# A change to a kernel

A Trainium2 kernel in raw Bass. Each change is traced through the code before it is run; then its result is given, and at the end why.

## The inputs

From the reference program:

~~~python
D_MODEL = 1024
BATCH = 1
SEQ = 1024
DEPTH = 1
DEC_BATCH = 1
DEC_SEQ = 32
PAST_LEN = 1024
CHUNK = 64
N_META = 16
HEAD_DIM = 64
FOX_HEADS = 8
SB_HEADS = 8
FOX_WIDTH = FOX_HEADS * HEAD_DIM
SB_WIDTH = SB_HEADS * HEAD_DIM
Q_BLOCK = 128
NORM_EPS = 1e-6
MASK_VALUE = -1e30
PEER_HEADS = 8
PEER_N_KEYS = 128
PEER_N_EXPERTS = PEER_N_KEYS * PEER_N_KEYS
PEER_DK = 256
PEER_HALF = PEER_DK // 2
PEER_TOPK = 16
PEER_BLOCK = 256
IN_SIZES = (FOX_WIDTH, FOX_WIDTH, FOX_WIDTH, FOX_HEADS, SB_WIDTH, SB_WIDTH, SB_WIDTH, D_MODEL, D_MODEL)
IN_WIDTH = sum(IN_SIZES)
SPLIT_POINTS = tuple(int(s) for s in np.cumsum(IN_SIZES)[:-1])
kernel_name = "gated_fox_stickbreak_peer_stream_step"
_drawn_inputs = setup_inputs
def setup_inputs(seed: int = 0) -> dict:
    key = jax.random.key(seed)
    ks = jax.random.split(key, 24)
    nrm = lambda k, shape, s=1.0: jax.random.normal(k, shape, jnp.float32) * s
    cache_len = N_META + PAST_LEN
    return {
        "x_prompt": nrm(ks[0], (BATCH, SEQ, D_MODEL)),
        "x_sample": nrm(ks[1], (DEC_BATCH, DEC_SEQ, D_MODEL)),
        "cache_fox_k": nrm(ks[2], (DEPTH, DEC_BATCH, cache_len, FOX_HEADS, HEAD_DIM)),
        "cache_fox_v": nrm(ks[3], (DEPTH, DEC_BATCH, cache_len, FOX_HEADS, HEAD_DIM)),
        "cache_fox_logf": jax.nn.log_sigmoid(2.0 + nrm(ks[4], (DEPTH, DEC_BATCH, cache_len, FOX_HEADS), 0.5)),
        "cache_sb_k": nrm(ks[5], (DEPTH, DEC_BATCH, cache_len, SB_HEADS, HEAD_DIM)),
        "cache_sb_v": nrm(ks[6], (DEPTH, DEC_BATCH, cache_len, SB_HEADS, HEAD_DIM)),
        "meta_tokens": nrm(ks[7], (N_META, D_MODEL)),
        "norm_mix": 1.0 + nrm(ks[8], (DEPTH, D_MODEL), 0.02),
        "w_in": nrm(ks[9], (DEPTH, D_MODEL, IN_WIDTH), D_MODEL ** -0.5),
        "b_forget": 2.0 + nrm(ks[10], (DEPTH, FOX_HEADS), 0.1),
        "fox_q_norm": 1.0 + nrm(ks[11], (DEPTH, HEAD_DIM), 0.02),
        "fox_k_norm": 1.0 + nrm(ks[12], (DEPTH, HEAD_DIM), 0.02),
        "w_o_fox": nrm(ks[13], (DEPTH, FOX_WIDTH, D_MODEL), FOX_WIDTH ** -0.5),
        "w_o_sb": nrm(ks[14], (DEPTH, SB_WIDTH, D_MODEL), SB_WIDTH ** -0.5),
        "w_out": nrm(ks[15], (DEPTH, D_MODEL, D_MODEL), D_MODEL ** -0.5),
        "norm_ffn": 1.0 + nrm(ks[16], (DEPTH, D_MODEL), 0.02),
        "w_peer_q": nrm(ks[17], (DEPTH, D_MODEL, PEER_HEADS * PEER_DK), D_MODEL ** -0.5),
        "peer_sub_keys_1": nrm(ks[18], (DEPTH, PEER_N_KEYS, PEER_HALF), PEER_HALF ** -0.5),
        "peer_sub_keys_2": nrm(ks[19], (DEPTH, PEER_N_KEYS, PEER_HALF), PEER_HALF ** -0.5),
        "expert_u": nrm(ks[20], (DEPTH, PEER_N_EXPERTS, D_MODEL), D_MODEL ** -0.5),
        "expert_v": nrm(ks[21], (DEPTH, PEER_N_EXPERTS, D_MODEL), PEER_HEADS ** -0.5),
    }
def setup_inputs(seed=0):
    import zlib
    import numpy as np
    out = dict(_drawn_inputs(seed))
    spreads = {}
    factors = {'cache_fox_logf': 74.27,
     'norm_mix': 2.693,
     'fox_q_norm': 5.33,
     'fox_k_norm': 3.129,
     'norm_ffn': 4.852}
    for name, (base, spread) in spreads.items():
        noise = np.random.default_rng([zlib.crc32(name.encode()), seed]).standard_normal(out[name].shape)
        drawn = base * np.exp(spread * noise) if base else spread * noise
        out[name] = __import__('jax').numpy.asarray(drawn.astype(out[name].dtype))
    for name, factor in factors.items():
        out[name] = (out[name] * factor).astype(out[name].dtype)
    return out
~~~

## The kernel

This version passes the check below. Parts that the changes do not touch are left out, as marked.

~~~python
from contextlib import ExitStack
import concourse.bass as bass
from concourse import mybir
F32 = mybir.dt.float32
F32R = mybir.dt.float32r
BF16 = mybir.dt.bfloat16
U32 = mybir.dt.uint32
ALU = mybir.AluOpType
ACT = mybir.ActivationFunctionType
AX = mybir.AxisListType
P = 128
D = 1024
KD = D // P
HEADS = 8
DH = 64
WID = HEADS * DH
META = 16
NP = META + 1024
NS = 32
PAST = META + 1024
KS = PAST + NS
# ... lines 22 to 27 stand in the diff
BANK = 512
START = 1
NK = 128
TOPK = 16
PAIRS = HEADS // 2
PW = 2 * DH
LOT = 4
# ... lines 35 to 56 stand in the diff
    for which, r0, n, at in parts:
        eng.dma_start(dests[which][at:at + n, :], src[r0:r0 + n, :]).then_inc(sem, 16)
    return 16 * len(parts)
class Chain:
    def __init__(self, eng, sem, base=0):
        self.eng, self.sem, self.base, self.n = eng, sem, base, 0
    def __call__(self, ins):
        self.n += 1
        ins.then_inc(self.sem, 1)
        self.eng.wait_ge(self.sem, self.base + self.n)
QK = (0, 1, 3, 4)
# ... lines 68 to 77 stand in the diff
        self.staged, self.normed, self.turned = {}, {}, {}
        self.s_stored, self.t_stored = {}, {}
        self.all_staged, self.all_turned, self.all_normed, self.all_s, self.all_t = [], [], [], [], []
        staged = normed = turned = 0
        slots, banks = [0] * 4, [0] * NT
        for g, tiles in enumerate(NEW):
# ... lines 84 to 102 left out
            self.all_turned.append(turned)
            self.all_normed.append(normed)
            self.all_s.append(list(slots))
            self.all_t.append(list(banks))
# ... lines 107 to 116 stand in the diff
    return [blocks[i:i + 4] for i in range(0, len(blocks), 4)]
class Plan:
    def __init__(self):
        self.units, self.pairs, self.cks = [], [], []
        self.first, self.end, self.first_pair = [], [], []
        for g, subs in enumerate(WAVES):
# ... lines 123 to 147 left out
        self.turns, at = [], 0
        for u in self.units:
            groups = turn_groups(u[5])
            self.turns.append([(at + i, b) for i, b in enumerate(groups)])
            at += len(groups)
        last = lambda xs, i: max(n for n, u in enumerate(self.units) if u[xs] == i)
        self.pair_last = [last(1, i) for i in range(len(self.pairs))]
# ... lines 155 to 169 stand in the diff
                done += w
# ... lines 171 to 179 stand in the diff
        return j % LOT == 0 or (j % LOT == 1 and j // LOT % 2 == 1)
def merge_steps(tiles):
    steps = [("outputs",), ("y", 0), ("y", 1), ("merged",), ("h", 0), ("h", 1), ("norm",), ("turned",)]
    picks = [(hp, ti) for hp in range(PAIRS) for ti in range(len(tiles))]
    for h in range(HEADS):
        ready = [x for x in picks[:1] if x[0] < h // 2]
        steps.append(("queries", h, ready[0] if ready else None))
        picks = picks[len(ready):]
    steps += [("halves", x) for x in picks]
# ... lines 189 to 198 stand in the diff
    cq = keep["cq"]
    ident, ident_b, masks, iota16 = consts["ident"], consts["ident_b"], consts["masks"], consts["iota16"]
    slots = ALL_SLOTS
    dve_slots = [sum(plan.on_dve(i) for i in range(k)) for k in range(slots + 1)]
    pe_slots = [k - n for k, n in enumerate(dve_slots)]
    with ExitStack() as ctx:
        sb = lambda n, s, d=F32: ctx.enter_context(nc.sbuf_tensor(n, s, d))
        sem = lambda n: ctx.enter_context(nc.semaphore(n))
        uv = [sb(f"uv{i}", [P, 2, D]) for i in range(NU)]
        nr = [sb(f"nr{i}", [P, D]) for i in range(3)]
        held = [sb(f"held{i}", [P, D]) for i in range(2)]
        diag = [sb(f"diag{i}", [P, P]) for i in range(ND)]
        rows_u = sb("rows_u", [P, 4, NK], U32)
        gw = sb("gw", [P, 4, NK])
# ... lines 213 to 217 left out
        rows_pk = sb("rows_pk", [P, NK // 4], U32)
        gw_pk = sb("gw_pk", [P, NK // 4])
        sel = sb("sel", [P, NS])
# ... lines 221 to 229 left out
        at = [0]
# ... lines 231 to 241 left out
        at[0] = ARENA - KINDS * (KS + 10 * PW + 2 * P)
# ... lines 243 to 245 left out
        at[0] = 0
        kt = [[kt0[k], carve(KS)] for k in range(KINDS)]
        vt = [[vt0[k], carve(10, PW)] for k in range(KINDS)]
# ... lines 249 to 253 left out
        at[0] = 0
        wring = [carve(CW) for _ in range(NW)]
        gates_at = at[0]
        gate = [carve(KINDS, D) for _ in range(2)]
# ... lines 258 to 260 left out
        xh = [carve(D) for _ in range(2)]
# ... lines 262 to 264 left out
        rest = [carve(4, NK) for _ in range(2)]
# ... lines 266 to 273 left out
        xt, xr = ot, xh
        at[0] = gates_at
# ... lines 276 to 282 left out
        at[0] = merged_at
        lt = carve(1 + META + 2 * P)[0:HEADS]
        ct = carve(1 + META + 2 * P)[0:HEADS]
        at[0] = project_end
# ... lines 287 to 289 left out
        ls, cs = carve(KS)[0:HEADS], carve(KS)[0:HEADS]
# ... lines 291 to 294 left out
        pv = ctx.enter_context(nc.psum_tensor("pv", [P, D], F32))
        pb = ctx.enter_context(nc.psum_tensor("pb", [P, 6, BANK], F32))
# ... lines 297 to 300 left out
        xt_in, xg_ready = sem("xt_in"), sem("xg_ready")
        xr_in = [sem(f"xr_in{i}") for i in range(2)]
# ... lines 303 to 319 left out
        turned, turned_out = sem("turned_b"), sem("turned_b_out")
        summed_up, o_out = sem("summed_up"), sem("o_out")
        gates_in = [sem(f"gates_in{i}") for i in range(2)]
        x_in = [sem(f"x_in_m{i}") for i in range(2)]
# ... lines 324 to 327 left out
        y_ready, merged = sem("y_ready"), sem("merged")
# ... lines 329 to 332 left out
        h_stored = sem("h_stored")
# ... lines 334 to 339 left out
        uv_in = [sem(f"uv_in{i}") for i in range(NU)]
        dotted, gelu, weighted = sem("dotted"), sem("gelu"), sem("weighted")
# ... lines 342 to 359 stand in the diff
            return PAIRS * plan.tiles[g][0]
        def tiles_to(g):
            return sum(len(x) for x in NEW[:g])
        def chunk_no(g, c):
            return g * (2 * COLS + CHUNKS) + c
        def wait_chunk_used(eng, n):
            g, c = divmod(n, 2 * COLS + CHUNKS)
            used = g * (COLS + 4)
            if c < 2 * COLS:
                if c % 2:
                    eng.wait_ge(proj_ready, proj.staged[g, c // 2, len(NEW[g]) - 1])
# ... lines 371 to 374 left out
            first, nt = plan.tiles[g][0], len(plan.tiles[g])
# ... lines 376 to 379 left out
            elif c < 4:
                eng.wait_ge(y_ready, 2 * first + (c // 2 + 1) * nt)
            else:
                eng.wait_ge(h_ready, 2 * first + (c // 2 - 1) * nt)
        with nc.Block() as block:
            @block.sync
            def _(sp):
                def load_pair(i):
                    g, sub, hp = plan.pairs[i]
# ... lines 389 to 405 stand in the diff
                            here(kt[k][b][:, 0:PAST], key_past[rows, :])
                            here(kt[k][b][:, PAST:KS], key[rows, NP:T])
                            here(vt[k][b][:, 0:8, :], v_past[META:PAST, rows].rearrange("(j p) n -> p j n", p=P))
                            here(vt[k][b][0:META, 8, :], v_past[0:META, rows])
                            here(vt[k][b][0:NS, 9, :], v_s[:, rows])
                def load_ck(i):
                    g, sub, h = plan.cks[i]
# ... lines 413 to 419 stand in the diff
                    wait_chunk_used(sp, n - NW)
                    sp.dma_start(wring[n % NW], io["w_stream"][c]).then_inc(chunk_in[n % NW], 16)
                def load_half(g, c):
                    n = chunk_no(g, c)
                    if n >= NW:
                        wait_chunk_used(sp, n - NW)
# ... lines 426 to 450 stand in the diff
                        sp.dma_start(dram["c_s"], cs).then_inc(c_stored, 16)
                def project(g):
                    if not g:
                        sp.dma_start(g_mix[:], io["norm_mix"]).then_inc(small_in, 16)
                        sp.dma_start(gam[:, 0, :], io["fox_q_norm"].partition_broadcast(P)).then_inc(small_in, 16)
                        sp.dma_start(gam[:, 1, :], io["fox_k_norm"].partition_broadcast(P)).then_inc(small_in, 16)
                        sp.dma_start(bf[:], io["b_forget"].partition_broadcast(P)).then_inc(small_in, 16)
                        sp.dma_start(wff[:], io["w_ff"].rearrange("(k p) n -> p k n", p=P)).then_inc(small_in, 16)
                        sp.dma_start(ls[:, 0:PAST], io["cache_logf_t"]).then_inc(small_in, 16)
# ... lines 460 to 465 stand in the diff
                    for c in range(COLS):
                        for n in (2 * c + NW, 2 * c + 1 + NW):
# ... lines 468 to 485 left out
                for g, tiles in enumerate(plan.tiles):
# ... lines 487 to 493 left out
                    sp.wait_ge(o_out, plan.end[g])
                    for c in range(NW):
# ... lines 496 to 523 stand in the diff
                    if k >= NU:
                        if plan.on_dve(k - NU):
                            pool.wait_ge(summed, dve_slots[k - NU + 1])
                        else:
                            pool.wait_ge(valued, pe_slots[k - NU + 1])
                    pool.indirect_dma_start(out=uv[k % NU][:].rearrange("p a n -> p (a n)"), out_offset=None,
                                            in_=io["expert_uv"][:, :],
                                            in_offset=bass.IndirectOffsetOnAxis(ap=slot_index(k), axis=0)
                                            ).then_inc(uv_in[k % NU], 16)
# ... lines 533 to 560 stand in the diff
            def _(pe):
                def scores(n):
# ... lines 563 to 567 left out
                    for m, c0, c1 in plan.pieces[n]:
                        if m >= 3:
                            kind, count = plan.taken[m - 3]
                            pe.wait_ge(piece_taken[kind], count)
                        masked = c1 > diag_at
                        mm = nc.tensor.matmul(pb[0:r, m % 3, 0:c1 - c0], qt[k][pair % 2][half, tj * P:tj * P + r],
                                              kt[k][pair % 2][half, c0:c1], start=True, stop=not masked)
                        if masked:
                            m0 = max(diag_at, c0)
                            mm = nc.tensor.matmul(pb[0:r, m % 3, m0 - c0:c1 - c0], ident_b[:, 0:r],
                                                  masks[:, k, m0 - diag_at:c1 - diag_at], start=False, stop=True)
                        mm.then_inc(scored, 1)
                def turn(n, group):
# ... lines 581 to 587 left out
                    for j, (slot, c0, w) in enumerate(blocks):
                        mm = nc.tensor.transpose(pb[0:w, 3 + i % 2, j * P:j * P + r], prob[k][plan.kind_no[n] % 2][0:r, c0:c0 + w],
                                                 ident[0:r, 0:r])
                    mm.then_inc(turned, 1)
                def values(n):
# ... lines 593 to 598 left out
                    for j, (slot, c0, w) in enumerate(blocks):
                        mm = nc.tensor.matmul(po[0:r], probt[n % 2][0:w, slot, 0:r],
                                              vt[k][pair % 2][0:w, slot, hh * DH:(hh + 1) * DH],
                                              start=j == 0, stop=j == len(blocks) - 1)
                    mm.then_inc(summed_up, 1)
                def background(b):
                    t = tile_of(b * LOT)
                    for k in range(b * LOT, (b + 1) * LOT):
# ... lines 607 to 614 stand in the diff
                        for c in range(2):
                            mm = nc.tensor.matmul(pv[:, c * BANK:(c + 1) * BANK], diag[n % ND][:],
                                                  uv[k % NU][:, 1, c * BANK:(c + 1) * BANK], start=n == first, stop=n == last)
                        mm.then_inc(valued, 1)
                def fold():
# ... lines 620 to 626 stand in the diff
                        if b:
                            background(b - 1)
                def attend(g):
                    n0, units = plan.first[g], plan.end[g] - plan.first[g]
# ... lines 631 to 640 left out
                def merge(g):
# ... lines 642 to 750 left out
                def project(g):
# ... lines 752 to 758 left out
                    def column_half(c, half):
# ... lines 760 to 762 left out
                        for ti, t in enumerate(tiles):
# ... lines 764 to 769 left out
                            if half:
                                mm.then_inc(proj_ready, 1)
                        if half == 0:
                            mm.then_inc(chunk_used, 1)
                    def turn_column(c, ti):
# ... lines 775 to 781 left out
                        for f in range(4):
                            mm = nc.tensor.transpose(pt[:, f * P:f * P + r], stage[proj.slot(c, ti)][0:r, f * P:(f + 1) * P], ident[0:r, 0:r])
                        mm.then_inc(col_turned, 1)
                    def turn_logs():
                        pe.wait_ge(logf_ready, g + 1)
                        for ti, t in enumerate(tiles):
                            r = rows_of(t)
                            mm = nc.tensor.transpose(pf[0:HEADS, ti * P:ti * P + r], logf[0:r, ti, :], ident[0:r, 0:r])
                        mm.then_inc(lt_ready, 1)
                    def turn_sums():
# ... lines 792 to 798 stand in the diff
                        pe.wait_ge(s_used, banks_before(g))
                        pe.wait_ge(q_out, wave_heads(g))
# ... lines 801 to 814 left out
                for g in range(len(WAVES)):
# ... lines 816 to 820 left out
                    attend(g)
                    merge(g)
# ... lines 823 to 829 stand in the diff
                def magnitudes(n):
# ... lines 831 to 834 left out
                    if i >= 2:
                        before = plan.unit_of[1, i - 2]
                        act.wait_ge(turned, plan.turns[before][-1][0] + 1)
                        act.wait_ge(exponent, i - 1)
                    z, mag = prob[1][i % 2], low[i % 2]
                    for m, c0, c1 in plan.pieces[n]:
                        act.wait_ge(scored, m + 1)
                        nc.scalar.activation(z[0:r, c0:c1], pb[0:r, m % 3, 0:c1 - c0], ACT.Copy)
                        nc.scalar.activation(mag[0:r, c0:c1], pb[0:r, m % 3, 0:c1 - c0], ACT.Abs).then_inc(piece_taken[1], 1)
# ... lines 844 to 978 left out
                def project(g):
# ... lines 980 to 988 left out
                    def store_column(c):
                        for ti, t in enumerate(tiles):
                            r, sem = rows_of(t), s_stored[proj.slot(c, ti)]
                            row = stage[proj.slot(c, ti)]
                            if c == 1:
                                act.wait_ge(normed, proj.normed[g, c, ti])
                                store_rows(act, (io["fk_p"], io["fk_s"]), row, t, sem)
                            elif c in (2, 4, 5):
                                act.wait_ge(staged, proj.staged[g, c, ti])
                                store_rows(act, {2: (io["fv_p"], io["fv_s"]), 4: (io["sk_p"], io["sk_s"]), 5: (io["sv_p"], io["sv_s"])}[c],
# ... lines 999 to 1005 stand in the diff
                            act.wait_ge(col_turned_out, n + 1)
                            for r0, w, at in positions(t):
                                act.dma_start(dram[SCRATCH[c]][:, at:at + w].rearrange("(g p) t -> p g t", p=P),
                                              tst[n % NT].rearrange("p (g t) -> p g t", g=4)[:, :, r0:r0 + w]).then_inc(t_stored[n % NT], 16)
                    def take_column(c, ti):
                        r, slot = rows_of(tiles[ti]), proj.slot(c, ti)
                        act.wait_ge(proj_ready, proj.staged[g, c, ti])
                        if c >= 2:
                            if c - 2 in QK:
                                act.wait_ge(col_turned, proj.turned[g, c - 2, ti] + 1)
# ... lines 1016 to 1080 left out
            def _(dve):
# ... lines 1082 to 1116 left out
                def dot(b):
                    row = normed_row(tile_of(b * LOT))
                    for k in range(b * LOT, (b + 1) * LOT):
                        dve.wait_ge(uv_in[k % NU], 16 * (k // NU + 1))
                        u = uv[k % NU][:, 0, :]
                        nc.vector.tensor_tensor_reduce(out=u, in0=u, in1=row[:], scale=1.0, scalar=0.0, op0=ALU.mult, op1=ALU.add,
                                                       accum_out=dots[b % 2][:, k % LOT:k % LOT + 1]).then_inc(dotted, 1)
                def weigh(b):
# ... lines 1125 to 1127 left out
                    if b >= 2:
                        dve.wait_ge(diag_made, pe_slots[(b - 1) * LOT])
# ... lines 1130 to 1136 stand in the diff
                            continue
# ... lines 1138 to 1163 stand in the diff
                        weigh(b)
                def attend(g):
                    n0, units = plan.first[g], plan.end[g] - plan.first[g]
# ... lines 1167 to 1174 left out
                def top16(values, scores, left, index):
                    rows = range(len(values))
                    first = [mark(nc.vector.max(values[i][:, 0:8], scores[i])) for i in rows]
                    taken = []
                    for i in rows:
                        dve.wait_ge(picked, first[i])
# ... lines 1181 to 1201 left out
                def pick_experts(t, ti, part):
# ... lines 1203 to 1224 left out
                    else:
# ... lines 1226 to 1233 left out
                        dve.wait_ge(picked, last)
                        last = mark(nc.vector.reciprocal(sm[0:r, 1], sm[0:r, 0]))
                        dve.wait_ge(picked, last)
                        last = mark(nc.vector.tensor_tensor(gw[0:r, t % 4].rearrange("p (h k) -> p h k", h=HEADS), ex[0:r],
                                                            sm[0:r, 1].unsqueeze(2).to_broadcast([r, HEADS, TOPK]), ALU.mult))
                        dve.wait_ge(picked, last)
                        dve.sem_inc(named, 1)
                def numbers(r, i):
                    grid = [r, HEADS, TOPK, TOPK]
                    last = mark(nc.vector.tensor_tensor(hit[0:r], caf[0:r, i].unsqueeze(3).to_broadcast(grid),
                                                        iota16[0:r].unsqueeze(1).unsqueeze(1).to_broadcast(grid), ALU.is_equal))
                    dve.wait_ge(picked, last)
                    last = mark(nc.vector.tensor_tensor(hit[0:r], hit[0:r], idf[0:r, i].unsqueeze(2).to_broadcast(grid), ALU.mult))
                    dve.wait_ge(picked, last)
                    last = mark(nc.vector.tensor_reduce(picked_e[0:r, i], hit[0:r], AX.X, ALU.add))
                    dve.wait_ge(picked, last)
                def merge(g):
                    tiles = plan.tiles[g]
                    def merge_rows(c):
# ... lines 1253 to 1259 stand in the diff
                                if k == 0:
                                    ins.then_inc(dve_step, 1)
                                    step.n += 1
                            step(ins)
                            nc.vector.tensor_tensor(gate[ti][0:r, 0, cols], gate[ti][0:r, 0, cols], gate[ti][0:r, 1, cols],
                                                    ALU.add).then_inc(merged, 1)
                    def add_rows(c):
# ... lines 1267 to 1273 stand in the diff
                        dve.wait_ge(g_in, 16 * (g + 1))
                        for ti, t in enumerate(tiles):
                            r = query_rows(t)
                            dve.wait_ge(h_sq, t + 1)
                            nc.vector.tensor_scalar(st[0:r, 1:2], st[0:r, 0:1], 1.0 / D, EPS, ALU.mult, ALU.add).then_inc(h_ms, 1)
# ... lines 1279 to 1281 left out
                            nc.vector.tensor_tensor(nr[t % 3][0:r], nr[t % 3][0:r], g_row[0:r], ALU.mult).then_inc(nr_ready, 1)
                    for s, name in enumerate(merge_steps(tiles)):
# ... lines 1284 to 1291 left out
                        elif name[0] == "halves":
                            pick_halves(g, *name[1])
                        elif name[0] == "experts":
# ... lines 1295 to 1300 stand in the diff
                    def head_norms(c):
                        for ti, t in enumerate(tiles):
                            r = rows_of(t)
                            row = stage[proj.slot(c, ti)][0:r]
# ... lines 1305 to 1307 left out
                            nc.vector.tensor_scalar(hs[0:r, ti, 0, :], hs[0:r, ti, 0, :], 1.0 / DH, EPS, ALU.mult, ALU.add).then_inc(hms, 1)
                        for ti, t in enumerate(tiles):
# ... lines 1310 to 1314 left out
                            nc.vector.tensor_tensor(by_head, by_head, gam[0:r, c, :].unsqueeze(1).to_broadcast([r, HEADS, DH]),
                                                    ALU.mult).then_inc(normed, 1)
# ... lines 1317 to 1378 left out
                for g in range(len(WAVES)):
                    project(g)
                    attend(g)
                    merge(g)
# ... lines 1383 to 1389 stand in the diff
        with nc.Block() as block:
            @block.gpsimd
# ... lines 1392 to 1404 left out
def build(nc, io):
    dram = {
# ... lines 1407 to 1409 left out
    dram = {n: nc.dram_tensor(f"scratch_{n}", list(s), F32, kind="Internal").ap() for n, s in dram.items()}
# ... lines 1411 to 1430 left out
def kernel(**inputs):
    import numpy as np
# ... lines 1433 to 1439 stand in the diff
    blocks = lambda m, w: m.reshape(m.shape[0] // P, P, m.shape[1] // w, w)
    wo = [blocks(a[n][0], BANK).transpose(2, 1, 0, 3).reshape(2, P, CW) for n in ("w_o_fox", "w_o_sb")]
    wout = blocks(a["w_out"][0], BANK).reshape(2, 4, P, 2, BANK).transpose(3, 0, 2, 1, 4).reshape(4, P, CW)
# ... lines 1443 to 1457 left out
    io = {n: nc.dram_tensor(n, list(v.shape), mybir.dt.from_np(v.dtype), kind="ExternalInput").ap() for n, v in arrays.items()}
    for n, shape, _ in OUTPUTS:
        io[n] = nc.dram_tensor(f"out_{n}", list(shape), F32, kind="ExternalOutput").ap()
# ... lines 1461 to 1463 left out
~~~

## The check

Each version is built for the chip and then run in the instruction-level simulator with its race detector on. The run must end, and the outputs must be finite and agree with the reference within bounds. A version can fail by a data race, a semaphore race, a deadlock, NaN or inf, wrong values, a read of memory that it has not written, or a refusal by the build. The simulator fills memory that was never written with NaN and refuses most reads of bytes that still belong to an earlier tile.

## Change 1, to the kernel above

~~~diff
--- before.py
+++ after.py
@@ -22,6 +22,7 @@
 T = NP + NS
 TILES = -(-T // P)
 LAST = T - (TILES - 1) * P
+SAMPLES = 1
 EPS = 1e-6
 MASK = -1e30
 KINDS = 2
@@ -35,22 +36,26 @@
 NU = 10
 ND = 4
 LOTS = NK // LOT
-WAVES = (((0,),), ((1, 2),), ((3, 4),), ((5, 6),), ((7,), (8,)))
+WAVES = (((0,), (1,)), ((2, 3),), ((4, 5),), ((6, 7),), ((8,),))
 CHUNKS = 16
 NW = 3
 CW = 4 * BANK
 ARENA = 22640
 def rows_of(t):
-    return P if t < TILES - 1 else LAST
+    return P if t != SAMPLES else LAST
+def prompt_no(t):
+    return t if t < SAMPLES else t - 1
+def first_row(t):
+    return t * P if t <= SAMPLES else (t - 1) * P + LAST
 def query_rows(t):
-    return P if t < TILES - 1 else NS
+    return P if t != SAMPLES else NS
 def row_parts(t):
-    if t < TILES - 1:
-        return [(0, 0, P, META + t * P)]
+    if t != SAMPLES:
+        return [(0, 0, P, META + prompt_no(t) * P)]
     return [(1, 0, NS, 0), (0, NS, META, 0)]
 def positions(t):
-    if t < TILES - 1:
-        return [(0, P, META + t * P)]
+    if t != SAMPLES:
+        return [(0, P, META + prompt_no(t) * P)]
     return [(0, NS, NP), (NS, META, 0)]
 def store_rows(eng, dests, src, t, sem):
     parts = row_parts(t)
@@ -68,10 +73,10 @@
 COLS = 10
 NT = 4
 SCRATCH = ("q_fox", "k_fox", None, "q_sb", "k_sb")
-NEW = [tuple(t for sub in subs for t in sub) for subs in WAVES[:-1]] + [(TILES - 2,)]
-NEW[0] = (0, TILES - 1)
-SHARE = {"project": 1.9, "attend": 0.56, "outputs": 0.8, "y": 1.5, "merged": 0.8, "h": 1.5, "norm": 0.8, "turned": 0.8,
-         "queries": 1.0, "halves": 1.0, "experts": 0.8}
+NEW = [sum(subs, ()) for subs in WAVES]
+SHARE = {"project": 1.4, "attend": 0.8, "outputs": 0.7, "y": 1.3, "merged": 0.7, "h": 1.3, "norm": 0.7, "turned": 0.7,
+         "queries": 0.9, "halves": 0.9, "experts": 0.75}
+LATE = ("turned", "queries", "halves", "experts")
 ON_VECTOR = {"project": 4, "y": 4, "h": 4, "outputs": 2, "merged": 2, "norm": 2, "turned": 2, "queries": 2, "halves": 0, "experts": 0}
 class Projections:
     def __init__(self):
@@ -107,10 +112,10 @@
     def slot(self, c, ti):
         return c % 2 * 2 + ti
 def keys_of(t):
-    return META + (t + 1) * P if t < TILES - 1 else KS
+    return META + (prompt_no(t) + 1) * P if t != SAMPLES else KS
 def key_blocks(t):
-    if t < TILES - 1:
-        return [(j, META + j * P, P) for j in range(t + 1)] + [(8, 0, META)]
+    if t != SAMPLES:
+        return [(j, META + j * P, P) for j in range(prompt_no(t) + 1)] + [(8, 0, META)]
     return [(j, META + j * P, P) for j in range(8)] + [(8, 0, META), (9, PAST, NS)]
 def turn_groups(t):
     blocks = key_blocks(t)
@@ -155,15 +160,17 @@
         self.ck_last = [max(n for n, u in enumerate(self.units) if u[2] == i and u[-1] == 0) for i in range(len(self.cks))]
         self.pair_loaded, total = [], [0, 0]
         for i, (g, sub, hp) in enumerate(self.pairs):
-            total[i % 2] += 16 * (12 if sub[0] == TILES - 1 else 8)
+            total[i % 2] += 16 * (12 if sub[0] == SAMPLES else 8)
             self.pair_loaded.append(total[i % 2])
         self.tiles = [sum(subs, ()) for subs in WAVES]
         self.lots, self.kind_of = {}, {}
         for g in range(1, len(WAVES)):
             steps = [(("project", g, c), "project", SHARE["project"] * len(NEW[g]) / 2) for c in range(COLS)]
             steps += [(("attend", g, s), "attend", SHARE["attend"]) for s in range(self.end[g] - self.first[g])]
-            steps += [(("merge", g, s), name[0], SHARE[name[0]]) for s, name in enumerate(merge_steps(self.tiles[g]))]
-            first, count = self.tiles[g - 1][0] * LOTS, len(self.tiles[g - 1]) * LOTS
+            steps += [(("merge", g, s), name[0], SHARE[name[0]] * (0.4 if g == 1 and name[0] in LATE else 1))
+                      for s, name in enumerate(merge_steps(self.tiles[g]))]
+            first = first_slot(self.tiles[g - 1][0]) // LOT
+            count = first_slot(self.tiles[g][0]) // LOT - first
             total, done = sum(w for _, _, w in steps), 0
             for step, kind, w in steps:
                 a = first + int(done * count / total + 1e-6)
@@ -171,9 +178,9 @@
                 self.lots[step] = range(a, first + int(done * count / total + 1e-6))
                 for b in self.lots[step]:
                     self.kind_of[b] = kind
-        self.rest = range(self.tiles[-1][0] * LOTS, ALL_SLOTS // LOT)
+        self.rest = range(first_slot(TILES - 1) // LOT, ALL_SLOTS // LOT)
     def on_dve(self, k):
-        j = k % NK
+        j = k
         kind = self.kind_of.get(k // LOT)
         if kind in ON_VECTOR:
             return j % LOT < ON_VECTOR[kind]
@@ -189,10 +196,12 @@
     return steps + [("experts", ti, part) for ti in range(len(tiles)) for part in range(EXPERT_PARTS)]
 EXPERT_PARTS = 5
 ALL_SLOTS = (TILES - 1) * NK + NK // 4
+def first_slot(t):
+    return t * NK if t <= SAMPLES else (t - 1) * NK + NK // 4
+def slots_to(t):
+    return first_slot(t + 1)
 def tile_of(k):
-    return min(k // NK, TILES - 1)
-def slots_to(t):
-    return (t + 1) * NK if t < TILES - 1 else ALL_SLOTS
+    return max(t for t in range(TILES) if first_slot(t) <= k)
 def stream(nc, io, dram, keep, consts):
     plan = Plan()
     proj = Projections()
@@ -342,18 +351,18 @@
         diag_made = sem("diag_made")
         summed, valued = sem("summed"), sem("valued")
         h_in = sem("h_in")
-        packed, sel_made, folded = sem("packed"), sem("sel_made"), sem("folded")
+        packed, sel_made, folded, cleared = sem("packed"), sem("sel_made"), sem("folded"), sem("cleared")
         closed, ended = sem("closed"), sem("ended")
         y_stored = sem("y_stored")
         act_step, dve_step = sem("act_step_b"), sem("dve_step_b")
         def normed_row(t):
-            return nr[t % 3] if t < TILES - 1 else nr[TILES % 3]
+            return nr[t % 3]
         def slot_index(k):
-            t, j = tile_of(k), k - tile_of(k) * NK
-            return rows_u[:, t % 4, j:j + 1] if t < TILES - 1 else rows_pk[:, j:j + 1]
+            t, j = tile_of(k), k - first_slot(tile_of(k))
+            return rows_u[:, t % 4, j:j + 1] if t != SAMPLES else rows_pk[:, j:j + 1]
         def lot_gates(b):
-            t, j = tile_of(b * LOT), b * LOT - tile_of(b * LOT) * NK
-            return gw[:, t % 4, j:j + LOT] if t < TILES - 1 else gw_pk[:, j:j + LOT]
+            t, j = tile_of(b * LOT), b * LOT - first_slot(tile_of(b * LOT))
+            return gw[:, t % 4, j:j + LOT] if t != SAMPLES else gw_pk[:, j:j + LOT]
         def wave_heads(g):
             return g * HEADS
         def banks_before(g):
@@ -389,17 +398,17 @@
                     if i >= 2:
                         sp.wait_ge(summed_up, plan.pair_last[i - 2] + 1)
                     rows = slice(hp * PW, (hp + 1) * PW)
-                    t0, n = sub[0], len(sub)
+                    t0, n = prompt_no(sub[0]), len(sub)
                     for k, (q, key, v_p, v_s, key_past, v_past) in enumerate((
                             (dram["q_fox"], dram["k_fox"], io["fv_p"], io["fv_s"], io["cache_fox_k_t"], io["cache_fox_v"]),
                             (dram["q_sb"], dram["k_sb"], io["sv_p"], io["sv_s"], io["cache_sb_k_t"], io["cache_sb_v"]))):
                         b = i % 2
                         here = lambda dst, src: sp.dma_start(dst, src).then_inc(pair_in[b], 16)
-                        if t0 < TILES - 1:
+                        if sub[0] != SAMPLES:
                             w = keys_of(sub[-1])
                             here(qt[k][b][:, 0:n * P], q[rows, META + t0 * P:META + (t0 + n) * P])
                             here(kt[k][b][:, 0:w], key[rows, 0:w])
-                            here(vt[k][b][:, 0:sub[-1] + 1, :], v_p[META:w, rows].rearrange("(j p) n -> p j n", p=P))
+                            here(vt[k][b][:, 0:t0 + n, :], v_p[META:w, rows].rearrange("(j p) n -> p j n", p=P))
                             here(vt[k][b][0:META, 8, :], v_p[0:META, rows])
                         else:
                             here(qt[k][b][:, 0:NS], q[rows, NP:T])
@@ -413,7 +422,7 @@
                     if i >= 3:
                         sp.wait_ge(minimum, plan.kind_no[plan.ck_last[i - 3]] + 1)
                     w, r = keys_of(sub[-1]), query_rows(sub[0])
-                    src = dram["c_p"] if sub[0] < TILES - 1 else dram["c_s"]
+                    src = dram["c_p"] if sub[0] != SAMPLES else dram["c_s"]
                     sp.dma_start(ck[i % 3][0:r, 0:w], src[h:h + 1, 0:w].to_broadcast([r, w])).then_inc(ck_in[i % 3], 16)
                 def load_chunk(g, c):
                     n = chunk_no(g, 2 * COLS + c)
@@ -426,25 +435,34 @@
                     src = io["w_main"][c % 2 * 4 * P:(c % 2 + 1) * 4 * P, c // 2 * BANK:(c // 2 + 1) * BANK]
                     sp.dma_start(wring[n % NW].rearrange("p (k n) -> p k n", k=4),
                                  src.rearrange("(k p) n -> p k n", p=P)).then_inc(chunk_in[n % NW], 16)
+                def pack_samples():
+                    t = SAMPLES
+                    sp.wait_ge(named, t + 1)
+                    for i in range(4):
+                        part, cols = slice(i * NS, (i + 1) * NS), slice(i * NS, (i + 1) * NS)
+                        sp.dma_start(rows_pk[part, :], rows_u[0:NS, t % 4, cols]).then_inc(packed, 16)
+                        sp.dma_start(gw_pk[part, :], gw[0:NS, t % 4, cols]).then_inc(packed, 16)
+                        if i:
+                            sp.dma_start(nr[t % 3][part, :], nr[t % 3][0:NS, :]).then_inc(packed, 16)
                 def load_rows(g):
                     if g:
                         sp.wait_ge(q_ready, wave_heads(g))
                     for ti, t in enumerate(NEW[g]):
                         r = rows_of(t)
                         sp.dma_start(xt[:, :, ti * P:ti * P + r],
-                                     io["x_t"][:, t * P:t * P + r].rearrange("(k p) n -> p k n", p=P)).then_inc(xt_in, 16)
+                                     io["x_t"][:, first_row(t):first_row(t) + r].rearrange("(k p) n -> p k n", p=P)).then_inc(xt_in, 16)
                     if g:
                         sp.wait_ge(h_stored, 16 * plan.tiles[g][0])
                     for ti, t in enumerate(NEW[g]):
                         r = rows_of(t)
-                        sp.dma_start(xr[ti][0:r], io["x"][t * P:t * P + r, :]).then_inc(xr_in[ti], 16)
+                        sp.dma_start(xr[ti][0:r], io["x"][first_row(t):first_row(t) + r, :]).then_inc(xr_in[ti], 16)
                 def store_forget(g):
                     sp.wait_ge(logf_ready, g + 1)
                     for ti, t in enumerate(NEW[g]):
                         store_rows(sp, (io["logf_p"], io["logf_s"]), logf[:, ti, :], t, v_stored)
                     sp.wait_ge(c_ready, g + 2)
                     if g:
-                        t, n = NEW[g][0], len(NEW[g]) * P
+                        t, n = prompt_no(NEW[g][0]), len(NEW[g]) * P
                         sp.dma_start(dram["c_p"][:, META + t * P:META + t * P + n], ct[:, 1:1 + n]).then_inc(c_stored, 16)
                     else:
                         sp.dma_start(dram["c_p"][:, 0:META + P], ct[:, 1:1 + META + P]).then_inc(c_stored, 16)
@@ -460,6 +478,8 @@
                     load_rows(g)
                     for c in range(NW):
                         load_half(g, c)
+                    if g == 1:
+                        pack_samples()
                     if not g:
                         for i, name in enumerate(("sub_keys_1_t", "sub_keys_2_t")):
                             sp.dma_start(skt[:, i, :], io[name]).then_inc(sk_in, 16)
@@ -496,28 +516,20 @@
                         load_chunk(g, c)
                     for ti, t in enumerate(tiles):
                         r = query_rows(t)
-                        sp.dma_start(gate[ti][0:r], dram["gates"][t * P:t * P + r, :].rearrange("p (k n) -> p k n", k=KINDS)).then_inc(gates_in[ti], 16)
+                        sp.dma_start(gate[ti][0:r], dram["gates"][first_row(t):first_row(t) + r, :].rearrange("p (k n) -> p k n", k=KINDS)).then_inc(gates_in[ti], 16)
                     for ti, t in enumerate(tiles):
                         r = query_rows(t)
-                        sp.dma_start(xh[ti][0:r], io["x"][t * P:t * P + r, :]).then_inc(x_in[ti], 16)
+                        sp.dma_start(xh[ti][0:r], io["x"][first_row(t):first_row(t) + r, :]).then_inc(x_in[ti], 16)
                     sp.dma_start(g_row, io["norm_ffn"].partition_broadcast(P)).then_inc(g_in, 16)
                     for c in range(NW, 8 + NW):
                         load_chunk(g, c)
                     for ti, t in enumerate(tiles):
                         r = query_rows(t)
                         sp.wait_ge(h_added, 2 * tiles[0] + len(tiles) + ti + 1)
-                        sp.dma_start(dram["h"][t * P:t * P + r, :], xh[ti][0:r]).then_inc(h_stored, 16)
+                        sp.dma_start(dram["h"][first_row(t):first_row(t) + r, :], xh[ti][0:r]).then_inc(h_stored, 16)
                     for c in range(8 + NW, CHUNKS):
                         load_chunk(g, c)
                     sp.wait_ge(h_stored, 16 * (tiles[-1] + 1))
-                t = TILES - 1
-                sp.wait_ge(named, TILES)
-                sp.wait_ge(dotted, slots_to(TILES - 3))
-                for i in range(4):
-                    part, cols = slice(i * NS, (i + 1) * NS), slice(i * NS, (i + 1) * NS)
-                    sp.dma_start(rows_pk[part, :], rows_u[0:NS, t % 4, cols]).then_inc(packed, 16)
-                    sp.dma_start(gw_pk[part, :], gw[0:NS, t % 4, cols]).then_inc(packed, 16)
-                    sp.dma_start(normed_row(t)[part, :], nr[t % 3][0:NS, :]).then_inc(packed, 16)
             @block.gpsimd
             def _(pool):
                 def gather(k):
@@ -533,28 +545,28 @@
                 def store_tile(t):
                     r = query_rows(t)
                     pool.wait_ge(ended, t + 1)
-                    dst = io["y_p"][t * P:(t + 1) * P, :] if t < TILES - 1 else io["y_s"]
-                    src = held[t % 2] if t < TILES - 1 else held[(t + 1) % 2]
-                    pool.dma_start(dst, src[0:r]).then_inc(y_stored, 16)
+                    at = prompt_no(t) * P
+                    dst = io["y_p"][at:at + P, :] if t != SAMPLES else io["y_s"]
+                    pool.dma_start(dst, held[t % 2][0:r]).then_inc(y_stored, 16)
                 def load_tile(t):
                     r = query_rows(t)
                     pool.wait_ge(h_stored, 16 * (plan.tiles[[t in x for x in plan.tiles].index(True)][-1] + 1))
                     if t >= 2:
-                        pool.wait_ge(y_stored, 16 * (t - 1 if t < TILES - 1 else t))
-                    dst = held[t % 2] if t < TILES - 1 else held[(t + 1) % 2]
-                    pool.dma_start(dst[0:r], dram["h"][t * P:t * P + r, :]).then_inc(h_in, 16)
+                        pool.wait_ge(y_stored, 16 * (t - 1))
+                    elif t == SAMPLES:
+                        pool.wait_ge(cleared, 1)
+                    pool.dma_start(held[t % 2][0:r], dram["h"][first_row(t):first_row(t) + r, :]).then_inc(h_in, 16)
                 for k in range(slots):
-                    t, j = tile_of(k), k - tile_of(k) * NK
+                    t, j = tile_of(k), k - first_slot(tile_of(k))
                     if j == 0:
-                        if t < TILES - 1:
+                        if t != SAMPLES:
                             pool.wait_ge(named, t + 1)
-                            load_tile(t)
                         else:
-                            pool.wait_ge(packed, 16 * 12)
+                            pool.wait_ge(packed, 16 * 11)
+                        load_tile(t)
                     gather(k)
                     if j == 5 * LOT and t:
                         store_tile(t - 1)
-                load_tile(TILES - 1)
                 store_tile(TILES - 1)
                 pool.wait_ge(y_stored, 16 * TILES)
             @block.tensor
@@ -607,8 +619,10 @@
                         if plan.on_dve(k):
                             continue
                         n = pe_slots[k]
-                        first, last = pe_slots[t * NK], pe_slots[slots_to(t)] - 1
+                        first, last = pe_slots[first_slot(t)], pe_slots[slots_to(t)] - 1
                         if n == first and t:
+                            if t - 1 == SAMPLES:
+                                fold()
                             pe.wait_ge(ended, t)
                         pe.wait_ge(uv_in[k % NU], 16 * (k // NU + 1))
                         pe.wait_ge(diag_made, n + 1)
@@ -620,7 +634,8 @@
                     pe.wait_ge(sel_made, 1)
                     pe.wait_ge(closed, 1)
                     for c in range(2):
-                        mm = nc.tensor.matmul(pb[0:NS, c, :], sel[:], held[(TILES - 1) % 2][:, c * BANK:(c + 1) * BANK], start=True, stop=True)
+                        mm = nc.tensor.matmul(pv[0:NS, c * BANK:(c + 1) * BANK], sel[:], held[SAMPLES % 2][:, c * BANK:(c + 1) * BANK],
+                                              start=True, stop=True)
                     mm.then_inc(folded, 1)
                 def beside(step):
                     for b in plan.lots.get(step, ()):
@@ -792,7 +807,7 @@
                         pe.wait_ge(c_ready, g + 2)
                         at = 1 if g else 1 + META
                         for ti, t in enumerate(tiles):
-                            src = ct[:, at + ti * P:at + (ti + 1) * P] if t < TILES - 1 else cs[:, PAST:KS]
+                            src = ct[:, at + ti * P:at + (ti + 1) * P] if t != SAMPLES else cs[:, PAST:KS]
                             mm = nc.tensor.transpose(pf[0:query_rows(t), ti * HEADS:(ti + 1) * HEADS], src, ident[0:HEADS, 0:HEADS])
                         mm.then_inc(cq_ready, 1)
                     if g:
@@ -823,7 +838,6 @@
                 for b in plan.rest:
                     background(b - 1)
                 background(plan.rest[-1])
-                fold()
             @block.scalar
             def _(act):
                 step = Chain(act, act_step)
@@ -999,7 +1013,7 @@
                                            row, t, sem)
                             elif c >= 6:
                                 act.wait_ge(staged, proj.staged[g, c, ti])
-                                act.dma_start(dram["gates"][t * P:t * P + r, (c - 6) * BANK:(c - 5) * BANK], row[0:r]).then_inc(sem, 16)
+                                act.dma_start(dram["gates"][first_row(t):first_row(t) + r, (c - 6) * BANK:(c - 5) * BANK], row[0:r]).then_inc(sem, 16)
                     def store_turned(c):
                         for ti, t in enumerate(tiles):
                             n = proj.turned[g, c, ti]
@@ -1130,7 +1144,7 @@
                         dve.wait_ge(summed, dve_slots[(b - 1) * LOT])
                     nc.vector.tensor_tensor(w[:], gel[b % 2][:], lot_gates(b), ALU.mult).then_inc(weighted, 1)
                     dve.wait_ge(weighted, b + 1)
-                    if b * LOT - t * NK == LOT and t:
+                    if b * LOT - first_slot(t) == LOT and t:
                         close(t - 1)
                     for k in range(b * LOT, (b + 1) * LOT):
                         if not plan.on_dve(k):
@@ -1138,26 +1152,19 @@
                         n, v = dve_slots[k], uv[k % NU][:, 1, :]
                         if n:
                             dve.wait_ge(summed, n)
-                        if k % NK == 0 and t < TILES - 1:
+                        if n == dve_slots[first_slot(t)]:
                             dve.wait_ge(h_in, 16 * (t + 1))
-                        if k == (TILES - 1) * NK:
-                            nc.vector.tensor_scalar(held[t % 2][:], v, w[:, k % LOT:k % LOT + 1], None, ALU.mult).then_inc(summed, 1)
-                        else:
-                            nc.vector.scalar_tensor_tensor(out=held[t % 2][:], in0=v, scalar=w[:, k % LOT:k % LOT + 1], in1=held[t % 2][:],
-                                                           op0=ALU.mult, op1=ALU.add).then_inc(summed, 1)
+                        nc.vector.scalar_tensor_tensor(out=held[t % 2][:], in0=v, scalar=w[:, k % LOT:k % LOT + 1], in1=held[t % 2][:],
+                                                       op0=ALU.mult, op1=ALU.add).then_inc(summed, 1)
                 def close(t):
                     dve.wait_ge(summed, dve_slots[slots_to(t)])
                     dve.wait_ge(valued, pe_slots[slots_to(t)])
-                    nc.vector.tensor_tensor(held[t % 2][:], held[t % 2][:], pv[:], ALU.add).then_inc(ended, 1)
-                def close_samples():
-                    t = TILES - 1
-                    row, res = held[t % 2], held[(t + 1) % 2][0:NS].rearrange("p (c n) -> p c n", c=2)
-                    dve.wait_ge(valued, pe_slots[ALL_SLOTS])
-                    dve.wait_ge(summed, dve_slots[ALL_SLOTS])
-                    nc.vector.tensor_tensor(row[:], row[:], pv[:], ALU.add).then_inc(closed, 1)
-                    dve.wait_ge(h_in, 16 * TILES)
-                    dve.wait_ge(folded, 1)
-                    nc.vector.tensor_tensor(res, res, pb[0:NS, 0:2, :], ALU.add).then_inc(ended, 1)
+                    ins = nc.vector.tensor_tensor(held[t % 2][:], held[t % 2][:], pv[:], ALU.add)
+                    if t == SAMPLES:
+                        ins.then_inc(closed, 1)
+                        dve.wait_ge(folded, 1)
+                        ins = nc.vector.tensor_copy(held[t % 2][0:NS], pv[0:NS])
+                    ins.then_inc(ended, 1)
                 def lots(step):
                     for b in plan.lots.get(step, ()):
                         dot(b)
@@ -1253,7 +1260,7 @@
                         cols = slice(c * BANK, (c + 1) * BANK)
                         for ti, t in enumerate(tiles):
                             r = query_rows(t)
-                            dve.wait_ge(gates_in[ti], 16 * (g + 1 if ti == 0 else g))
+                            dve.wait_ge(gates_in[ti], 16 * (g + 1))
                             dve.wait_ge(y_ready, 2 * tiles[0] + c * len(tiles) + ti + 1)
                             for k in range(KINDS):
                                 ins = nc.vector.tensor_tensor(gate[ti][0:r, k, cols], gate[ti][0:r, k, cols], pb[0:r, ti * 2 + k, :], ALU.mult)
@@ -1267,7 +1274,7 @@
                         cols = slice(c * BANK, (c + 1) * BANK)
                         for ti, t in enumerate(tiles):
                             r = query_rows(t)
-                            dve.wait_ge(x_in[ti], 16 * (g + 1 if ti == 0 else g))
+                            dve.wait_ge(x_in[ti], 16 * (g + 1))
                             dve.wait_ge(h_ready, 2 * tiles[0] + c * len(tiles) + ti + 1)
                             nc.vector.tensor_tensor(xh[ti][0:r, cols], xh[ti][0:r, cols], pb[0:r, ti * 2 + c, :], ALU.add).then_inc(h_added, 1)
                     def norm():
@@ -1295,6 +1302,7 @@
                             pick_experts(tiles[name[1]], name[1], name[2])
                         lots(("merge", g, s))
                 step(nc.vector.memset(ones[:], 1.0))
+                nc.vector.memset(held[SAMPLES % 2][:], 0.0).then_inc(cleared, 1)
                 nc.vector.tensor_reduce(sel[:], ident[:].rearrange("p (s t) -> p t s", s=4), AX.X, ALU.add).then_inc(sel_made, 1)
                 def project(g):
                     tiles = NEW[g]
@@ -1383,7 +1391,7 @@
                 for b in plan.rest:
                     dot(b)
                     weigh(b)
-                close_samples()
+                close(TILES - 1)
 def constants(nc, consts):
     with ExitStack() as ctx:
         made = ctx.enter_context(nc.semaphore("made"))
@@ -1433,7 +1441,7 @@
     import concourse.bacc as bacc
     from concourse.bass_utils import run_bass_kernel_spmd
     a = {n: np.asarray(x) for n, x in inputs.items()}
-    x = np.concatenate([a["x_prompt"][0], a["x_sample"][0], a["meta_tokens"]], axis=0)
+    x = np.concatenate([a["x_prompt"][0][:P], a["x_sample"][0], a["meta_tokens"], a["x_prompt"][0][P:]], axis=0)
     w_in = a["w_in"][0]
     ff = 3 * WID
     turn = lambda m: m.transpose(1, 0)
~~~

### Trace

1. The diff, in order.
 - Constants and helpers: the sample tile moves from number 8 to number 1 (`SAMPLES`). `WAVES` becomes (0),(1) | 2,3 | 4,5 | 6,7 | 8. `first_row` and `prompt_no` map rows.
 - `NEW`, `SHARE` and `LATE`: shares of background lots. `ON_VECTOR` is unchanged.
 - `Plan`: lots and rest by `first_slot`; `on_dve` uses `j = k`.
 - Names: `cleared` added; `normed_row`, `slot_index`, `lot_gates` re-indexed.
 - sync: loads re-indexed; `pack_samples` moves from the tail into `project(1)`.
 - gpsimd: `load_tile` and `store_tile` use `held[t % 2]` for all tiles; `packed` wait is 16*11.
 - tensor: `fold()` moves from the end into `background`, output in `pv`.
 - scalar: gate rows.
 - vector: `close` absorbs `close_samples`; `held[1]` memset; gate and x counts.

2. Row arithmetic. T = 1040+32 = 1072, TILES = 9, LAST = 48. `first_row` gives 0, 128, 176, ..., 944; tile 8 ends at 1072. The host order is 128 prompt, 32 sample, 16 meta, 896 prompt rows, and it matches. `dram["gates"]` already took rows to 8*128+48 = 1072. `dram["h"]` previously needed only 1056 rows and now needs 1072; its shape is on a left-out line, so nothing rests on it.

3. Slots. `first_slot`: 0, 128, 160, 288, ..., 928, and 1056 for t = 9. Lots: wave 1 gets 0..39, wave 2 gets 40..103, wave 3 104..167, wave 4 168..231, rest 232..263. All 264 lots are covered once.

4. Are the packed sample rows ready when gathered? `pack_samples` waits `named` >= 2, then issues 2+3+3+3 = 11 DMAs. Pool waits 176. Vector's dots wait on `uv_in` of gathers issued after that, so `rows_pk`, `gw_pk` and `nr[1]` are ordered. `named` 2 needs only wave 0's merge, whose chunks sync has already issued. Slot 1 of `rows_u` is next written for tile 5 in wave 2, after tile 1's dots. This closes.

5. Does a norm overwrite `nr` too soon? Tile 3 in wave 1 reuses `nr[0]` of tile 0, which needs 32 lots done before the norm step. Wave 1 weights: project 10*1.4 = 14; attend 32 units*0.8 = 25.6; outputs to `("h", 1)` 6.6; norm 0.7; late steps 17.2*0.4 = 6.88; total 53.78. Lots before norm: 46.2*40/53.78 = 34.4, so 34. In wave 2, 46 of 64 precede tile 5's norm. Both suffice.

6. Are the upper 96 rows of `held[1]` defined? `memset(held[SAMPLES % 2][:], 0.0).then_inc(cleared, 1)` writes them, and `load_tile(1)` waits `cleared` before the DMA into rows 0..31. Vector reads after `h_in` 32. The residual is in group 0 only, so the fold counts it once.

7. Is the fold ordered on `pv`? `close(1)` adds `pv` into `held[1]` and raises `closed`. `fold()` waits `closed`, writes `pv[0:NS]`, raises `folded`. Vector then copies `pv[0:NS]` and raises `ended`, on which PE waits before tile 2's first product. Each matmul spans one 512-column bank, and the copy has one PSUM input into SBUF. No race remains here.

8. That handshake is two-way, however: Vector stops inside `close(1)` until PE reaches `fold()`. When does each side arrive?
 - Vector: `if b * LOT - first_slot(t) == LOT and t: close(t - 1)`. With first_slot(2) = 160 this is b = 41.
 - PE: `fold()` sits under `if n == first and t`, after `if plan.on_dve(k): continue`. It therefore runs only at the first slot of tile 2 that is not on Vector.

9. Placing lot 41. Wave 2 weights: 14 + 25.6 + 7.3 + 17.2 = 64.1 for 64 lots, about 0.998 lot per unit. Project step 0 ends at 1.398 (lot 40), step 1 at 2.796 (lot 41), step 9 at 13.98 (lot 52). So lots 40..52 have kind "project", and Vector meets `close(1)` at project column 1 of wave 2.

10. Placing the first PE slot of tile 2. `ON_VECTOR["project"]` is 4, and `j % LOT < 4` is always true, so slots 160..211 are all on Vector. For `background(40)` to `background(52)`, PE hits `continue` each time. Attend step 0 ends at 14.78 (lot 53), step 1 at 15.57 (lot 54). "attend" is absent from `ON_VECTOR`, so lot 53 has PE slots. `beside` calls `background(b - 1)`, hence `background(53)`, and with it the first `fold()`, comes with lot 54 in attend step 1 of wave 2.

11. Can PE get from project column 1 to attend step 1 with Vector stopped? In `project`, Vector's `head_norms` raises `normed` for columns 0 and 1. PE's `turn_sums` has `pe.wait_ge(c_ready, g + 2)` for the running sums in `ct`; the line that raises it is left out. In attention, `scores` waits `piece_taken[kind]` from the fourth piece on. ScalarE raises only kind 1 in the printed lines. Tile 4 has 16+4*128 = 528 keys, two pieces per unit, so the second unit's last piece already needs the first unit's piece 0. ck loads are paced by `minimum`, counted by kind-0 units. Fox units thus need a minimum, elementwise work with ck, and the Vector queue has its own `attend(g)` that starts only after `project(2)`. The exact raising lines are left out, but some Vector work of project or attend in wave 2 is evidently needed before PE passes two attention units.

12. Could another engine free Vector? `folded` is raised only in `fold()`, and its only call is in `background`. The Trainium skill's overview page says each engine has its own instruction stream and synchronises only through semaphores; Vector cannot step past `dve.wait_ge(folded, 1)`. The wait is in program order, so it is the same on every schedule. For other tiles `close` waits only on `valued`, which PE raises from earlier lots; there the dependence is one-way.

13. Remaining places. `gates_in` and `x_in` reach 16*(g+1) for both slots, since waves 0..3 all have two tiles. `y_stored` at `load_tile(t)`, 16*(t-1), covers tile t-2. `close(TILES - 1)` takes the ordinary branch. These close.

14. Weighing. Layout, packing, clearing and the `pv` order hold. The fold is the fault: Vector would halt at lot 41 in wave 2's projection while PE comes to the fold only in wave 2's attention, which depends on Vector work queued behind the halt. The forecast is a cycle that stops the run. What stays open is only the left-out lines of step 11 and the size of `dram["h"]`.

Verdict before the run: it deadlocks (chance of passing: 13 in 100).

### Result

The version deadlocked.

~~~text
DeadlockException: Deadlock detected!
simulate(): machine quiescent with 17 timeline(s) still parked — deadlock:
  core 0 I-15104: parked on SemWait { wait: SyncWait { sync_type: semaphore, id: 199, ant_name: Some("dotted"), wait_mode: sem_ge_imm, wait_value: Some(172), wait_reg: None }, receive_overhead_ns: 4 }
  core 0 I-1668: parked on SemWait { wait: SyncWait { sync_type: semaphore, id: 203, ant_name: Some("summed"), wait_mode: sem_ge_imm, wait_value: Some(97), wait_reg: None }, receive_overhead_ns: 8 }
  core 0 I-21355: parked on SemWait { wait: SyncWait { sync_type: semaphore, id: 208, ant_name: Some("folded"), wait_mode: sem_ge_imm, wait_value: Some(1), wait_reg: None }, receive_overhead_ns: 7 }
[cut]
~~~

## Trying a fix

Steps 8 to 10 found it. Vector is parked on `folded` 1 in `close(1)` at lot 41. The `summed` wait for 97 fits the gather of slot 173: 92 Vector slots before slot 160, 4 in lot 40, then slot 164. The `dotted` wait for 172 needs lot 42. The rest is cut. A repair needs one-way waits in separate project steps.

~~~diff
--- before.py
+++ after.py
@@ -616,4 +616,6 @@
                 def background(b):
                     t = tile_of(b * LOT)
+                    if b * LOT == first_slot(SAMPLES + 1) + LOT:
+                        fold()
                     for k in range(b * LOT, (b + 1) * LOT):
                         if plan.on_dve(k):
@@ -622,6 +624,4 @@
                         first, last = pe_slots[first_slot(t)], pe_slots[slots_to(t)] - 1
                         if n == first and t:
-                            if t - 1 == SAMPLES:
-                                fold()
                             pe.wait_ge(ended, t)
                         pe.wait_ge(uv_in[k % NU], 16 * (k // NU + 1))
@@ -1147,4 +1147,7 @@
                     if b * LOT - first_slot(t) == LOT and t:
                         close(t - 1)
+                    if b * LOT == first_slot(SAMPLES + 1) + 4 * LOT:
+                        dve.wait_ge(folded, 1)
+                        nc.vector.tensor_copy(held[SAMPLES % 2][0:NS], pv[0:NS]).then_inc(ended, 1)
                     for k in range(b * LOT, (b + 1) * LOT):
                         if not plan.on_dve(k):
@@ -1161,9 +1164,5 @@
                     dve.wait_ge(valued, pe_slots[slots_to(t)])
                     ins = nc.vector.tensor_tensor(held[t % 2][:], held[t % 2][:], pv[:], ALU.add)
-                    if t == SAMPLES:
-                        ins.then_inc(closed, 1)
-                        dve.wait_ge(folded, 1)
-                        ins = nc.vector.tensor_copy(held[t % 2][0:NS], pv[0:NS])
-                    ins.then_inc(ended, 1)
+                    ins.then_inc(closed if t == SAMPLES else ended, 1)
                 def lots(step):
                     for b in plan.lots.get(step, ()):
~~~

Vector raises `closed` in lot 41, project step 1; `background(41)` folds in step 2; Vector copies in lot 44, step 3. The copy precedes the gather pause of `store_tile(1)` after slot 180, and the first tensor product of tile 2 in lot 53 still waits for `ended` 2. Tile 2 sums in `held[0]` meanwhile. The main risks are the left-out order of work inside the project steps and a later fault that the stop hid; both look smaller than the gain. Chance of passing: 84 in 100.

The patched version passed the check.

The run confirms that the stop is gone and that no later fault was hidden; it shows nothing for a chip, where the patched version was not run. The patch cures the fault and keeps the change. One slot number above is wrong: the gather parked on `summed` 97 is that of slot 174, not 173. It waits for slot 164, ten slots earlier, while the gather of slot 173 needs only 96. The same section says "A repair needs one-way waits in separate project steps", which is too strict. The code needs only that PE reaches `fold()` without Vector work behind the wait. The step numbers rest on left-out unit counts, and `LOT` and `4 * LOT` fit these shares.

## Why change 1 failed

The rule is from the code: a wait stops its engine until the raise is reached, so the raise must not depend on work queued behind the wait. In the original kernel `fold()` ran unconditionally at PE's end, and no Vector work followed `close_samples()`. A chip would likely hang too: the Trainium skill's overview says engines synchronise only through semaphores.

The trace in hindsight. The forecast was right. Steps 8 to 10 decided it. Step 12 is inexact in saying that `close` waits only on `valued`: it also waits on `summed`, which Vector raises itself, so the dependence on PE is still one-way. Step 11 rested on left-out lines for what PE needs from Vector during wave 2, as did the 32 attention units in step 5 and the size of `dram["h"]` in step 2. The parked wait on `folded` settles that `fold()` was never completed, though not which wait held PE. The patched version passes with the same row map, so the doubt about `dram["h"]` closes for the simulator.

To carry over. When a call that raises a semaphore is moved, find the first place where it is actually reached, past any `continue`, and check that nothing needed to get there is queued behind the other engine's wait on that semaphore.
